# A change to a kernel

A Trainium2 kernel in raw Bass for eight cores. Each change is traced through the code before it is run; then its result is given, and at the end why.

## The inputs

From the reference program:

~~~python
D_MODEL = 2048
BATCH = 2
SEQ = 8192
DEPTH = 1
CHUNK = 128
A_HEADS = 8
A_WIDTH = D_MODEL
A_HEAD_DIM = A_WIDTH // A_HEADS
B_WIDTH = D_MODEL
CONV_WIDTH = 3
N_BRANCH = 2
DN_ALPHA = (2.0 * DEPTH) ** 0.25
DN_BETA = (8.0 * DEPTH) ** -0.25
LN_EPS = 1e-5
IN_WIDTHS = (A_WIDTH, A_WIDTH, A_WIDTH, B_WIDTH, B_WIDTH, B_WIDTH, B_WIDTH, D_MODEL, D_MODEL)
IN_COLS = 3 * A_WIDTH + 4 * B_WIDTH + N_BRANCH * D_MODEL
def setup_inputs(seed: int = 0) -> dict:
    key = jax.random.key(seed)
    ks = jax.random.split(key, 16)
    nrm = jax.random.normal
    x = nrm(ks[0], (BATCH, SEQ, D_MODEL), jnp.float32)
    w_in = nrm(ks[1], (DEPTH, D_MODEL, IN_COLS), jnp.float32) * D_MODEL ** -0.5
    b_gate = 0.02 * nrm(ks[2], (DEPTH, N_BRANCH * D_MODEL), jnp.float32)
    ln_v_g = 1.0 + 0.02 * nrm(ks[3], (DEPTH, A_WIDTH), jnp.float32)
    ln_v_b = 0.02 * nrm(ks[4], (DEPTH, A_WIDTH), jnp.float32)
    w_s = nrm(ks[5], (DEPTH, A_HEADS, CHUNK, CHUNK), jnp.float32) * (0.5 * CHUNK ** -0.5)
    b_s = 1.0 + 0.02 * nrm(ks[6], (DEPTH, A_HEADS, CHUNK), jnp.float32)
    conv_w = nrm(ks[7], (DEPTH, CONV_WIDTH, B_WIDTH), jnp.float32) * CONV_WIDTH ** -0.5
    conv_b = 0.02 * nrm(ks[8], (DEPTH, B_WIDTH), jnp.float32)
    w_oa = nrm(ks[9], (DEPTH, A_WIDTH, D_MODEL), jnp.float32) * (A_WIDTH ** -0.5 * DN_BETA)
    w_ob = nrm(ks[10], (DEPTH, B_WIDTH, D_MODEL), jnp.float32) * (B_WIDTH ** -0.5 * DN_BETA)
    w_out = nrm(ks[11], (DEPTH, D_MODEL, D_MODEL), jnp.float32) * (D_MODEL ** -0.5 * DN_BETA)
    ln_g = 1.0 + 0.02 * nrm(ks[12], (DEPTH, D_MODEL), jnp.float32)
    ln_b = 0.02 * nrm(ks[13], (DEPTH, D_MODEL), jnp.float32)
    return {"x": x, "w_in": w_in, "b_gate": b_gate, "ln_v_g": ln_v_g, "ln_v_b": ln_v_b,
            "w_s": w_s, "b_s": b_s, "conv_w": conv_w, "conv_b": conv_b,
            "w_oa": w_oa, "w_ob": w_ob, "w_out": w_out, "ln_g": ln_g, "ln_b": ln_b}
~~~

## The kernel

This version passes the check below. Parts that the changes do not touch are left out, as marked.

~~~python
import numpy as np
import concourse.bass as bass
import concourse.mybir as mybir
from concourse.bass_utils import run_bass_kernel_spmd
F32 = mybir.dt.float32
BF16 = mybir.dt.bfloat16
U8 = mybir.dt.uint8
ALU = mybir.AluOpType
AF = mybir.ActivationFunctionType
N_CORES = 8
D = 2048
KC = D // 128
SEQ = 8192
TOK = 2048
HALO = 2
LN_EPS = 1e-5
DN_ALPHA = 2.0 ** 0.25
NV = 8
NSLAB = 8 + 64 + 32
NQ = 160
NCH = TOK // 128
TILES = ((1, 1), (1, 0), (0, 1), (0, 0))
def q_u(h, tp): return 4 * h + 2 * tp
def q_z(h, tp): return 4 * h + 2 * tp + 1
def q_b(j, m, tp): return 32 + 8 * j + 2 * m + tp
def q_g(s, tp): return 96 + 2 * s + tp if s < 13 else 122 + 3 * tp + s - 13
def q_o(tp, pr, b, r): return 128 + 16 * tp + 4 * pr + 2 * b + r
def w_uz(h, m): return NV + 2 * h + m
def w_b(j, m): return NV + 16 + 4 * j + m
def w_g(s): return NV + 48 + s
def w_o(q): return NV + 64 + q - 128
SLAB_OF = [0] * NQ
SIDE_OF = [0] * NQ
for _tp in range(2):
    for _h in range(8):
        for _m in range(2):
            SLAB_OF[q_u(_h, _tp) + _m] = w_uz(_h, _m)
            SIDE_OF[q_u(_h, _tp) + _m] = _tp
    for _j in range(8):
        for _m in range(4):
            SLAB_OF[q_b(_j, _m, _tp)] = w_b(_j, _m)
            SIDE_OF[q_b(_j, _m, _tp)] = _tp
    for _s in range(16):
        SLAB_OF[q_g(_s, _tp)] = w_g(_s)
        SIDE_OF[q_g(_s, _tp)] = _tp
    for _q in range(128 + 16 * _tp, 144 + 16 * _tp):
        SLAB_OF[_q] = w_o(_q)
        SIDE_OF[_q] = (_q // 2) % 2
FIRST_Q = {w: SLAB_OF.index(w) for w in range(NV, NSLAB)}
LAST_Q = {w: NQ - 1 - SLAB_OF[::-1].index(w) for w in range(NV, NSLAB)}
V_ITEMS = [[(0, 0), (0, 1), (1, 0), (1, 1), (0, 2), (0, 3), (1, 2), (1, 3)]] + [[divmod(i, 4) for i in range(8)]] * 15
def v_head(g, hh): return 2 * (g // 4) + hh
def v_done(h): return 8 * (4 * (h // 2) + 3) + (8 if h % 2 else 4)
def mx_tiles(h, tp): return [4 * (4 * (h // 2) + 2 * tp + t) + 2 * (h % 2) + dh for t in range(2) for dh in range(2)]
LOAD_AT = {w: LAST_Q[w - 3] + 1 if w - 3 >= NV else 0 for w in range(NV + 2, NSLAB)}
SUMS_AT = {w: LAST_Q[w - 2] + 1 if w - 2 >= NV else 0 for w in range(NV + 1, NSLAB)}
W_OWN = w_g(15)
SUMS_AT[W_OWN] = FIRST_Q[W_OWN] - 1
def sums_of(w): return 2 if w == W_OWN else w % 2
DG = [(c, n) for p in range(2) for c in range(4) for n in (2 * p, 2 * p + 1)]
DG += [(c, n) for c in range(4, NCH) for n in range(4)]
NXY = 6
def build_program():
    nc = bass.Bass("TRN2", target_bir_lowering=False)
    xT_d = nc.dram_tensor("xT", [16, 128, 2048], F32, kind="ExternalInput").ap()
    xh_d = nc.dram_tensor("xh", [128, 32], F32, kind="ExternalInput").ap()
    xtok_d = nc.dram_tensor("xtok", [TOK, D], F32, kind="ExternalInput").ap()
    w_v_d = nc.dram_tensor("w_v", [8, 128, 4096], F32, kind="ExternalInput").ap()
    w_q_d = nc.dram_tensor("w_q", [64, 128, 4096], F32, kind="ExternalInput").ap()
    w_o_d = nc.dram_tensor("w_o", [16, 128, 4096], F32, kind="ExternalInput").ap()
    w_out_d = nc.dram_tensor("w_out", [4, 128, 8192], F32, kind="ExternalInput").ap()
    wsT_d = nc.dram_tensor("wsT", [128, 8 * 128], F32, kind="ExternalInput").ap()
    bs_t = nc.dram_tensor("bs", [8, 128], F32, kind="ExternalInput")
    pp_d = nc.dram_tensor("pp", [128, 128], F32, kind="ExternalInput").ap()
    lng_t = nc.dram_tensor("lng", [1, D], F32, kind="ExternalInput")
    lnb_t = nc.dram_tensor("lnb", [1, D], F32, kind="ExternalInput")
    out_d = nc.dram_tensor("out", [TOK, D], F32, kind="ExternalOutput").ap()
    mx_d = nc.dram_tensor("mx_s", [16, 128, 4, 512], F32).ap()
    y_d = nc.dram_tensor("y_s", [4, 128, 7, 8, 512], BF16).ap()
    g_d = nc.dram_tensor("g_s", [32, 128, 4, 512], F32).ap()
    wo_s = nc.dram_tensor("wo_s", [16, 128, 4096], BF16).ap()
    wf_s = nc.dram_tensor("wf_s", [4, 128, 8192], BF16).ap()
    mg_d = nc.dram_tensor("mg_s", [4, 128, 16, 512], BF16).ap()
    XB = 57344
    RAW_O = 2 * XB
    R2_O = RAW_O + 3 * 8192
    T_O = R2_O + 32768
    PP_O = T_O + 36864
    ST_O = PP_O + 576
    XH_O = ST_O + 2048
    ARENA = XH_O + 64
    assert ARENA <= 212000, ARENA
    arena = nc.alloc_sbuf_tensor("arena", [128, ARENA], U8)
    ps = nc.alloc_psum_tensor("ps", [128, 8, 512], F32)
    def view(off, nbytes, dt, pattern=None, **kw):
        v = arena[:, off:off + nbytes].bitcast(dt)
        if pattern is not None:
            v = v.rearrange(pattern, **kw)
        return v
    XR = [[view(s * XB + b * 8192, 8192, BF16, "p (k t) -> p k t", k=8) for b in range(7)] for s in range(2)]
    XRX = [[view(s * XB + b * 8192, 8192, BF16, "p (h k t) -> p k h t", h=2, k=8) for b in range(7)] for s in range(2)]
    XRF = [[view(s * XB + b * 8192, 8192, BF16) for b in range(7)] for s in range(2)]
    XTRA = [[view(R2_O + s * 16384 + b * 8192, 8192, BF16) for b in range(2)] for s in range(2)]
    def xplain(tp, par, j):
        if par == j:
            return XRF[tp][par]
        return XTRA[tp][0] if par == 0 else XTRA[tp][1]
    RAW = [view(RAW_O + i * 8192, 8192, BF16) for i in range(3)]
    SUMS_O = (R2_O, R2_O + 10240, T_O + 26624)
    SUMS = [view(o, 10240, BF16, "p (s k c) -> p s k c", s=5, k=8) for o in SUMS_O]
    SUMF = [view(o, 10240, BF16, "p (s f) -> p s f", s=5) for o in SUMS_O]
    S2 = [view(R2_O + 20480 + i * 2048, 2048, F32) for i in range(2)]
    TE = view(R2_O + 24576, 2048, F32)
    GB = view(R2_O + 26624, 2048, F32)
    GV = [view(T_O + i * 1024, 1024, F32) for i in range(12)]
    VH = [view(T_O + 12288 + i * 512, 512, BF16) for i in range(16)]
    CC = view(T_O + 20480, 8192, F32, "p (k t) -> p k t", k=16)
    WSB = view(T_O + 28672, 2048, BF16, "p (h t) -> p h t", h=8)
    MX = [view(T_O + 30720 + i * 2048, 2048, F32) for i in range(3)]
    MXB = view(T_O, 8192, F32, "p (s t) -> p s t", s=4)
    UB = view(T_O + 12288, 8192, F32, "p (s t) -> p s t", s=4)
    YS = view(T_O + 20512, 9216, BF16, "p (s t) -> p s t", s=9)
    SZ = [view(T_O + 30720 + i * 2048, 2048, F32) for i in range(2)]
    HB = [view(T_O + i * 8200, 8200, F32) for i in range(2)]
    TMP = view(T_O + 16400, 4096, F32)
    HBH = view(T_O, 16400, F32, "p (c t) -> p c t", c=2)[:, :, 0:2]
    GT = [view(T_O + i * 8192, 8192, F32, "p (s t) -> p s t", s=4) for i in range(2)]
    OG = [[view(T_O + (1 - b) * 16384 + r * 8192, 8192, F32, "p (s t) -> p s t", s=4) for r in range(2)] for b in range(2)]
    MGT = [view(o, 4096, BF16, "p (c t f) -> p c t f", c=2, t=2) for o in (T_O + 32768, R2_O + 28672)]
    WO = [view((n // 2) * XB + (n % 2) * 16384, 16384, BF16, "p (k n) -> p k n", k=KC) for n in range(4)]
    WOF = [view((n // 2) * XB + (n % 2) * 16384, 16384, BF16) for n in range(4)]
    MGS = [view(s * XB + 32768, 16384, BF16, "p (k t) -> p k t", k=KC) for s in range(2)]
    XY = [view(RAW_O + i * 8192, 8192, F32) for i in (2, 0, 3, 1, 4, 5)]
    LNG = view(T_O, 8192, F32)
    LNB = view(T_O + 8192, 8192, F32)
    PP = view(PP_O, 512, F32)
    STAT = view(ST_O, 2048, F32)
    XHS = STAT[:, 160:164]
    XHALO = view(XH_O, 64, BF16, "p (k t) -> p k t", k=KC)
    S_WSF = view(16384, 4096, F32, "p (h t) -> p h t", h=8)
    S_WSF2 = view(16384, 4096, F32)
    S_BS = view(20480, 4096, F32, "p (h t) -> p h t", h=8)
    S_ONE = view(24576, 512, F32)
    NHALF = STAT[:, 128:136]
    EPS_AP = STAT[:, 144:145]
    def pp_lnvg(dc): return PP[:, dc:dc + 1]
    def pp_lnvb(dc): return PP[:, 16 + dc:16 + dc + 1]
    def pp_convw(k, g): return PP[:, 32 + k * 16 + g:32 + k * 16 + g + 1]
    def pp_convb(g): return PP[:, 80 + g:80 + g + 1]
    def pp_bgate(i): return PP[:, 96 + i:96 + i + 1]
    def mv_of(g): return STAT[:, 32 + (g % 2) * 16:48 + (g % 2) * 16].rearrange("p (c t) -> p c t", c=8)
    def rs_of(g): return STAT[:, 64 + (g % 2) * 16:72 + (g % 2) * 16]
    def ve_of(g): return STAT[:, 96 + (g % 2) * 16:104 + (g % 2) * 16]
    def last_blocks(): return [XY[(NCH - 1) % NXY][:, n * 512:(n + 1) * 512] for n in range(4)]
    def d_base(c): return 192 + (c % 6) * 48
    def b21(q): return ps[:, 4 * (q % 2), :]
    def b12(q): return ps[:, 4 * (q % 2) + 1, :]
    def b11(q): return ps[:, 4 * (q % 2) + 2, :]
    def b22(q): return ps[:, 4 * (q % 2) + 3, :]
    def bank(q, k): return (b22, b21, b12, b11)[k](q)
    def plain(w, i, j): return RAW[w % 3].rearrange("p (j i k c) -> p j i k c", j=2, i=2, k=8)[:, j, i]
    def plainf(w, i, j): return RAW[w % 3].rearrange("p (j i f) -> p j i f", j=2, i=2)[:, j, i]
    s_wc = nc.alloc_semaphore("s_wc")
    s_set = nc.alloc_semaphore("s_set")
    s_setp = nc.alloc_semaphore("s_setp")
    s_ones = nc.alloc_semaphore("s_ones")
    s_tri = nc.alloc_semaphore("s_tri")
    s_pp = nc.alloc_semaphore("s_pp")
    s_wsd = nc.alloc_semaphore("s_wsd")
    s_bsd = nc.alloc_semaphore("s_bsd")
    s_xh = nc.alloc_semaphore("s_xh")
    s_x = [nc.alloc_semaphore("s_x%d" % i) for i in range(8)]
    s_raw = [nc.alloc_semaphore("s_raw%d" % i) for i in range(3)]
    s_v = nc.alloc_semaphore("s_v")
    s_gv = nc.alloc_semaphore("s_gv")
    s_dv = nc.alloc_semaphore("s_dv")
    s_rs = nc.alloc_semaphore("s_rs")
    s_mp = nc.alloc_semaphore("s_mp")
    s_mx = nc.alloc_semaphore("s_mx")
    s_mxs = [nc.alloc_semaphore("s_mxs%d" % i) for i in range(3)]
    s_xs = nc.alloc_semaphore("s_xs")
    s_ws = nc.alloc_semaphore("s_ws")
    s_q = nc.alloc_semaphore("s_q")
    s_st = nc.alloc_semaphore("s_st")
    s_s2 = nc.alloc_semaphore("s_s2")
    s_con = nc.alloc_semaphore("s_con")
    s_mxl = nc.alloc_semaphore("s_mxl")
    s_um = nc.alloc_semaphore("s_um")
    s_y = nc.alloc_semaphore("s_y")
    s_yn = nc.alloc_semaphore("s_yn")
    s_ys = nc.alloc_semaphore("s_ys")
    s_hp = nc.alloc_semaphore("s_hp")
    s_ha = nc.alloc_semaphore("s_ha")
    s_hd = nc.alloc_semaphore("s_hd")
    s_tm = nc.alloc_semaphore("s_tm")
    s_cv = nc.alloc_semaphore("s_cv")
    s_gs = [nc.alloc_semaphore("s_gs%d" % i) for i in range(2)]
    s_yb = [[nc.alloc_semaphore("s_yb%d_%d" % (s, b)) for b in range(7)] for s in range(2)]
    s_og = [[[nc.alloc_semaphore("s_og%d_%d_%d" % (b, r, k)) for k in range(4)] for r in range(2)] for b in range(2)]
    s_mg = nc.alloc_semaphore("s_mg")
    s_ms = [[nc.alloc_semaphore("s_ms%d_%d" % (r, t)) for t in range(2)] for r in range(2)]
    s_wo = [nc.alloc_semaphore("s_wo%d" % i) for i in range(4)]
    s_ml = [nc.alloc_semaphore("s_ml%d" % i) for i in range(2)]
    s_ln = nc.alloc_semaphore("s_ln")
    s_xy = [nc.alloc_semaphore("s_xy%d" % i) for i in range(NXY)]
    s_d = nc.alloc_semaphore("s_d")
    s_res = nc.alloc_semaphore("s_res")
    s_bn = nc.alloc_semaphore("s_bn")
    s_ag = nc.alloc_semaphore("s_ag")
    s_sd = nc.alloc_semaphore("s_sd")
    s_rc = nc.alloc_semaphore("s_rc")
    s_nm = nc.alloc_semaphore("s_nm")
    s_lg = nc.alloc_semaphore("s_lg")
    s_lz = nc.alloc_semaphore("s_lz")
    s_lb = nc.alloc_semaphore("s_lb")
    s_out = [nc.alloc_semaphore("s_out%d" % i) for i in range(NXY)]
    def dv_st(g, c): return 25 * g + 2 * c + 1
    def dv_mv(g, c): return 25 * g + 2 * c + 2
    def dv_ve(g): return 25 * g + 17
    def dv_vh(g, c): return 25 * g + 18 + c
    def y_uz(h, tp): return 2 * h + tp
    def y_b(j, tp): return 16 + 2 * j + tp
    def run_pe(e):
        def raw(w):
            e.wait_ge(s_raw[w % 3], 16 * (w // 3 + 1))
        def product(out, lhs, rhs, more=False):
            for k in range(8):
                m = e.matmul(out, lhs[:, k], rhs[:, k], start=(k == 0 and not more), stop=(k == 7), skip_group_check=more)
            m.then_inc(s_q, 1)
        def v_group(g):
            tp, t = divmod(g % 4, 2)
            for i, (hh, c) in enumerate(V_ITEMS[g]):
                n = 8 * g + i
                h = v_head(g, hh)
                wv = RAW[h % 3].rearrange("p (k c) -> p k c", k=KC)
                if c == 0:
                    raw(h)
                if g < 4 and hh == 0 and c % 2 == 0:
                    e.wait_ge(s_x[2 * g + c // 2], 32)
                if n >= 4:
                    e.wait_ge(s_gv, n - 3)
                for k in range(KC):
                    xk = xplain(tp, k % 2, t).rearrange("p (h k t) -> p h k t", h=2, k=8)
                    m = e.matmul(ps[:, n % 4, 0:256], xk[:, c // 2, k // 2, (c % 2) * 128:(c % 2 + 1) * 128], wv[:, k, :],
                                 start=(k == 0), stop=(k == KC - 1))
                m.then_inc(s_v, 1)
        def mix(g):
            for i in range(4):
# ... lines 249 to 251 left out
                if g > 0:
                    e.wait_ge(s_mx, 4 * (g - 1) + i + 1)
                else:
                    e.wait_ge(s_set, 18)
                for c4 in range(4):
# ... lines 257 to 259 left out
        def halo_rows(q, w):
            for i in range(2):
                for k in range(KC):
                    m = e.matmul(b22(q)[:, 2 * i:2 * i + 2], plain(w, i, k % 2)[:, k // 2, :], XHALO[:, k, :], start=(k == 0), stop=(k == KC - 1))
            m.then_inc(s_hp, 1)
        def quad(q):
            w, s = SLAB_OF[q], SIDE_OF[q]
            j, ph = divmod(q - 32, 8)
            first_halo = 32 <= q < 96 and ph == 0
            second_halo = 32 <= q < 96 and ph == 2
            ysrc = 16 * ((q - 128) // 16 + 1) if q >= 128 else 0
            mov = XR[s] if q >= 128 else XRX[s]
            raw(w)
            e.wait_ge(s_ws, 5 * (w - NV) + 1)
            if q == 0:
                e.wait_ge(s_xs, 10)
            if first_halo or second_halo:
                if j == 0 and first_halo:
                    e.wait_ge(s_xh, 16)
                e.wait_ge(s_con, 4 * (q - 2) + 1)
                halo_rows(q, w)
            if q >= 2:
                e.wait_ge(s_con, 4 * (q - 2) + 2)
            else:
                e.wait_ge(s_gv, 125) if q == 0 else e.wait_ge(s_mx, 61)
            if ysrc:
                e.wait_ge(s_yb[s][0], ysrc)
            product(b21(q), SUMS[sums_of(w)][:, 1], mov[0])
            if q >= 2:
                e.wait_ge(s_con, 4 * (q - 2) + 3)
            else:
                e.wait_ge(s_gv, 126) if q == 0 else e.wait_ge(s_mx, 62)
            if ysrc:
                e.wait_ge(s_yb[s][3], ysrc)
            product(b12(q), plain(w, 0, 0), mov[3])
            if q >= 2:
                e.wait_ge(s_con, 4 * (q - 2) + 4)
            else:
                e.wait_ge(s_gv, 127) if q == 0 else e.wait_ge(s_mx, 63)
            if ysrc:
                e.wait_ge(s_yb[s][2], ysrc)
            e.wait_ge(s_ws, 5 * (w - NV) + 2)
            product(b11(q), SUMS[sums_of(w)][:, 0], mov[2])
            if q < 2:
                e.wait_ge(s_gv, 128) if q == 0 else e.wait_ge(s_mx, 64)
            if first_halo:
                e.wait_ge(s_ha, j + 1)
# ... lines 307 to 336 left out
        for q in range(1, NQ):
            quad(q)
        for dg, (c, n) in enumerate(DG):
            tb = c // 4
            if c == 0 or (c % 4 == 0 and n == 0):
                e.wait_ge(s_ml[tb % 2], 16 * (tb // 2 + 1))
                if c == 0:
                    e.wait_ge(s_wo[n], 16)
            if dg < 8:
                e.wait_ge(s_con, 4 * (159 if dg < 4 else 160))
            else:
                e.wait_ge(s_res, dg - 7)
            for k in range(KC):
# ... lines 350 to 352 left out
    def run_act(e):
        def second(q):
            e.wait_ge(s_q, 7 * q + 1)
            if q >= 2:
                e.wait_ge(s_st, 6 * (q - 2) + 1)
            e.activation(out=S2[q % 2], in_=b21(q), func=AF.Copy).then_inc(s_s2, 1)
        def tile_done(q, k):
            e.wait_ge(s_st, 6 * q + (3, 4, 5, 6)[k])
        def store_mg(u, r, t):
            tp, pr = divmod(u, 4)
            ee = 2 * pr + r
            e.wait_ge(s_mg, 4 * (2 * u + r) + (3 if t else 4))
            e.dma_start(out=mg_d[tp * 2 + t][:, 2 * ee:2 * ee + 2, :], in_=MGT[r][:, :, t, :]).then_inc(s_ms[r][t], 16)
        def last_tap(j, tp, c):
            cv = 2 * (2 * j + tp) + 1 - c
            e.wait_ge(s_con, 4 * q_b(j, 1, tp) + (2 if c else 4))
            e.wait_ge(s_cv, 2 * cv)
            e.activation(out=TMP, in_=HB[c][:, 2 + tp * 1024:1026 + tp * 1024], func=AF.Identity,
                         bias=pp_convb(2 * j + c), scale=pp_convw(2, 2 * j + c)).then_inc(s_tm, 1)
# ... lines 372 to 376 left out
        for h in range(8):
            for tp in range(2):
                n = y_uz(h, tp)
                q = q_u(h, tp)
                second(q)
                for k, (c, t) in enumerate(TILES):
                    tile_done(q, k)
                    if n > 0:
                        e.wait_ge(s_y, 4 * (n - 1) + k + 1)
                    else:
                        e.wait_ge(s_mp, 64)
                    e.activation(out=UB[:, 2 * c + t, :], in_=bank(q, k), func=AF.Gelu_apprx_tanh).then_inc(s_con, 1)
                q = q_z(h, tp)
                second(q)
                for k in range(4):
                    tile_done(q, k)
                    if 4 * n + k >= 2:
                        e.wait_ge(s_y, 4 * n + k - 1)
                    else:
                        for i in range(3):
                            e.wait_ge(s_mxs[i], 16 * len(range(i, 64, 3)))
                    e.activation(out=SZ[k % 2], in_=bank(q, k), func=AF.Silu).then_inc(s_con, 1)
        for j in range(8):
            for tp in range(2):
# ... lines 401 to 405 left out
                second(q)
                for k, (c, t) in enumerate(TILES):
                    tile_done(q, k)
                    e.wait_ge(s_y, 4 * y_b(j, 0))
# ... lines 410 to 423 left out
                second(q)
                for k in range(4):
                    tile_done(q, k)
                    e.wait_ge(s_y, 4 * n + k - 1)
                    e.activation(out=SZ[k % 2], in_=bank(q, k), func=AF.Silu).then_inc(s_con, 1)
        for q in range(96, 128):
            s = SLAB_OF[q] - w_g(0)
            i = q - 96
            second(q)
            for k, (c, t) in enumerate(TILES):
                tile_done(q, k)
                if k == 0:
                    e.wait_ge(s_y, 128)
                    e.wait_ge(s_gs[i % 2], 16 * (i // 2))
                e.activation(out=GT[i % 2][:, 2 * c + t, :], in_=bank(q, k), func=AF.Sigmoid,
                             bias=pp_bgate((s % 2) * 16 + (s // 2) * 2 + c)).then_inc(s_con, 1)
        for q in range(128, NQ):
            second(q)
            if q > 130 and (q - 1) // 2 % 2:
                u, r = (q - 129) // 4, (q - 1) % 2
                for t in (1, 0):
                    store_mg(u, r, t)
        for t in (1, 0):
            store_mg(7, 1, t)
        for c in range(NCH):
            so = d_base(c)
            e.wait_ge(s_ag, c + 1)
            if c >= 6:
                e.wait_ge(s_rc, 2 * (c - 6) + 1)
            e.activation(out=STAT[:, so + 28:so + 29], in_=STAT[:, so + 25:so + 26], func=AF.Sqrt, bias=EPS_AP).then_inc(s_sd, 1)
            e.wait_ge(s_rc, 2 * c + 2)
            for blk in [XY[c % NXY]] if c < NCH - 1 else last_blocks():
                e.activation(out=blk, in_=blk, func=AF.Identity, bias=STAT[:, so + 31:so + 32],
                             scale=STAT[:, so + 30:so + 31]).then_inc(s_nm, 1)
        for n in (1, 3):
            e.wait_ge(s_lz, n + 1)
            e.dma_start(out=out_d[(NCH - 1) * 128:, n * 512:(n + 1) * 512], in_=last_blocks()[n]).then_inc(s_out[(NCH - 1) % NXY], 16)
    def run_dve(e):
        def xsum(tp, b):
            i, j, op = {2: ((0, 0), (1, 1), ALU.add), 3: ((0, 1), (1, 1), ALU.subtract), 4: ((1, 0), (0, 0), ALU.subtract),
                        5: ((0, 0), (0, 1), ALU.add), 6: ((1, 0), (1, 1), ALU.add)}[b]
            for t in range(4):
                e.wait_ge(s_x[tp * 4 + t], 32)
            e.tensor_tensor(out=XRF[tp][b], in0=xplain(tp, *i), in1=xplain(tp, *j), op=op).then_inc(s_xs, 1)
        def wsum(w, i):
            k, (ai, aj), (bi, bj), op, used = ((1, (1, 0), (1, 1), ALU.add, 1), (0, (0, 0), (1, 1), ALU.add, 3),
                                               (3, (1, 0), (0, 0), ALU.subtract, 4), (2, (0, 0), (0, 1), ALU.add, 6),
                                               (4, (0, 1), (1, 1), ALU.subtract, 7))[i]
            if i == 0:
                e.wait_ge(s_raw[w % 3], 16 * (w // 3 + 1))
            if w == NV:
                e.wait_ge(s_v, 8 * 14)
            elif w == NV + 1:
                e.wait_ge(s_v, 128)
            elif w == W_OWN:
                e.wait_ge(s_ys, 16 * 32)
            else:
                e.wait_ge(s_q, 7 * LAST_Q[w - 2] + used)
            e.tensor_tensor(out=SUMF[sums_of(w)][:, k], in0=plainf(w, ai, aj), in1=plainf(w, bi, bj), op=op).then_inc(s_ws, 1)
        def begin(q):
            for w in range(NV + 1, NSLAB):
                if SUMS_AT[w] == q:
                    for i in range(5):
                        wsum(w, i)
        def t32(q):
            e.wait_ge(s_s2, q + 1)
            e.wait_ge(s_q, 7 * q + 2)
            e.tensor_tensor(out=TE, in0=b12(q), in1=S2[q % 2], op=ALU.subtract).then_inc(s_st, 1)
        def t321(q):
            e.wait_ge(s_st, 6 * q + 1)
            e.wait_ge(s_q, 7 * q + 3)
            e.tensor_tensor(out=TE, in0=TE, in1=b11(q), op=ALU.add).then_inc(s_st, 1)
        def d22(q):
            e.wait_ge(s_st, 6 * q + 2)
            e.wait_ge(s_q, 7 * q + 4)
            e.tensor_tensor(out=b22(q), in0=TE, in1=b22(q), op=ALU.add).then_inc(s_st, 1)
        def c22(q):
            t32(q)
            t321(q)
            d22(q)
        def g21(q):
            e.wait_ge(s_q, 7 * q + 5)
            e.tensor_tensor(out=GB, in0=TE, in1=b21(q), op=ALU.add).then_inc(s_st, 1)
        def g12(q):
            e.wait_ge(s_st, 6 * q + 4)
            e.wait_ge(s_q, 7 * q + 6)
            e.tensor_tensor(out=GB, in0=GB, in1=b12(q), op=ALU.subtract).then_inc(s_st, 1)
        def c11(q):
            e.wait_ge(s_st, 6 * q + 5)
            e.wait_ge(s_q, 7 * q + 7)
            e.tensor_tensor(out=b11(q), in0=GB, in1=b11(q), op=ALU.add).then_inc(s_st, 1)
        def mix_out(g, tiles):
            for i in tiles:
                n = 4 * g + i
                dc = 2 * v_head(g, i // 2) + i % 2
                e.wait_ge(s_mp, n + 1)
                if n >= 3:
                    e.wait_ge(s_mxs[n % 3], 16 * (n // 3))
                e.scalar_tensor_tensor(out=MX[n % 3].rearrange("p (c t) -> p c t", c=4),
                                       in0=ps[:, 4 + i, :].rearrange("p (c t) -> p c t", c=4), scalar=pp_lnvg(dc),
                                       in1=CC[:, dc, :].unsqueeze(1).broadcast_to([128, 4, 128]),
                                       op0=ALU.mult, op1=ALU.add).then_inc(s_mx, 1)
        def y_slot(k): return (1, 8, 7, 0)[k]
        def y_tile(n, k, qz, a):
            e.wait_ge(s_con, 4 * qz + k + 1)
            if k == 0 and n > 0:
                e.wait_ge(s_ys, 16 * n)
            e.tensor_tensor(out=YS[:, y_slot(k), :], in0=a, in1=SZ[k % 2], op=ALU.mult).then_inc(s_y, 1)
        def y_sums(n):
            e.wait_ge(s_y, 4 * n + 4)
            e.tensor_tensor(out=YS[:, 2, :], in0=YS[:, 0, :], in1=YS[:, 1, :], op=ALU.add).then_inc(s_yn, 1)
            e.tensor_tensor(out=YS[:, 3, :], in0=YS[:, 7, :], in1=YS[:, 1, :], op=ALU.subtract).then_inc(s_yn, 1)
            e.tensor_tensor(out=YS[:, 4, :], in0=YS[:, 8, :], in1=YS[:, 0, :], op=ALU.subtract).then_inc(s_yn, 1)
            e.tensor_tensor(out=YS[:, 5, :], in0=YS[:, 0, :], in1=YS[:, 7, :], op=ALU.add).then_inc(s_yn, 1)
            e.tensor_tensor(out=YS[:, 6, :], in0=YS[:, 8, :], in1=YS[:, 1, :], op=ALU.add).then_inc(s_yn, 1)
        def conv_of(j, tp, c): return 2 * (2 * j + tp) + 1 - c
        def conv1(j, tp, c):
            cv, o = conv_of(j, tp, c), tp * 1024
            e.wait_ge(s_tm, cv + 1)
            if tp == 0:
                e.wait_ge(s_hd, j + 1)
            e.scalar_tensor_tensor(out=TMP, in0=HB[c][:, o + 1:o + 1025], scalar=pp_convw(1, 2 * j + c), in1=TMP,
                                   op0=ALU.mult, op1=ALU.add).then_inc(s_cv, 1)
        def conv0(j, tp, c):
            cv, o = conv_of(j, tp, c), tp * 1024
            e.wait_ge(s_cv, 2 * cv + 1)
            e.scalar_tensor_tensor(out=HB[c][:, o:o + 1024], in0=HB[c][:, o:o + 1024], scalar=pp_convw(0, 2 * j + c), in1=TMP,
                                   op0=ALU.mult, op1=ALU.add).then_inc(s_cv, 1)
        e.memset(S_ONE, 1.0).then_inc(s_ones, 1)
        e.memset(NHALF, -0.5)
        e.memset(EPS_AP, LN_EPS).then_inc(s_set, 1)
        for g in range(16):
            MV, RS, VE = mv_of(g), rs_of(g), ve_of(g)
            for c in range(8):
                n = 8 * g + c
                st6 = STAT[:, (c % 2) * 16:(c % 2) * 16 + 6]
                e.wait_ge(s_gv, n + 1)
                e.bn_stats(out=st6, in_=GV[n % 12]).then_inc(s_dv, 1)
                e.wait_ge(s_dv, dv_st(g, c))
                e.bn_aggr(out=MV[:, c, :], in_=st6).then_inc(s_dv, 1)
            e.wait_ge(s_dv, dv_mv(g, 7))
            e.tensor_scalar(out=VE, in0=MV[:, :, 1], scalar1=LN_EPS, scalar2=None, op0=ALU.add).then_inc(s_dv, 1)
            if g > 0:
                mix_out(g - 1, (0, 1, 2))
            e.wait_ge(s_rs, g + 1)
            if g >= 2:
                e.wait_ge(s_mp, 4 * (g - 1))
            for c, (hh, c4) in enumerate(V_ITEMS[g]):
                e.tensor_scalar(out=VH[(g % 2) * 8 + hh * 4 + c4], in0=GV[(8 * g + c) % 12], scalar1=MV[:, c, 0:1], scalar2=RS[:, c:c + 1],
                                op0=ALU.subtract, op1=ALU.mult).then_inc(s_dv, 1)
            if g > 0:
                mix_out(g - 1, (3,))
            if g == 0:
# ... lines 577 to 581 left out
                for dc in range(16):
                    h = dc // 2
                    e.scalar_tensor_tensor(out=CC[:, dc, :], in0=ps[:, 4 + h // 4, (h % 4) * 128:(h % 4 + 1) * 128], scalar=pp_lnvb(dc),
                                           in1=S_BS[:, h, :], op0=ALU.mult, op1=ALU.add).then_inc(s_set, 1)
                e.wait_ge(s_set, 18)
            if 3 <= g <= 12:
# ... lines 588 to 591 left out
        for h in range(8):
            for tp in range(2):
# ... lines 594 to 610 left out
                g21(q)
                for k, (c, t) in enumerate(TILES):
                    e.wait_ge(s_um, 4 * n + k + 1)
                    y_tile(n, k, q, UB[:, 2 * c + t, :])
                    if k == 0:
                        g12(q)
                    elif k == 1:
                        c11(q)
                y_sums(n)
        def h_tile(j, tp, k):
            c, t = TILES[k]
            q = q_b(j, 1, tp)
            hb = HB[c][:, 2 + tp * 1024 + t * 512:514 + tp * 1024 + t * 512]
            if k == 0:
                e.wait_ge(s_con, 4 * q_b(j, 0, tp) + 4)
            e.wait_ge(s_st, 6 * q + 3 + k)
            e.tensor_tensor(out=hb, in0=hb, in1=bank(q, k), op=ALU.mult).then_inc(s_con, 1)
        def bb_tile(j, tp, k):
            c, t = TILES[k]
            q = q_b(j, 2, tp)
            cvt = HB[c][:, tp * 1024 + t * 512:512 + tp * 1024 + t * 512]
            e.wait_ge(s_st, 6 * q + 3 + k)
            e.wait_ge(s_cv, 4 * (2 * j + tp) + (2 if c else 4))
            e.tensor_tensor(out=cvt, in0=cvt, in1=bank(q, k), op=ALU.mult).then_inc(s_con, 1)
        def yb_tile(j, tp, k):
            c, t = TILES[k]
            e.wait_ge(s_con, 4 * q_b(j, 2, tp) + k + 1)
            y_tile(y_b(j, tp), k, q_b(j, 3, tp), HB[c][:, tp * 1024 + t * 512:512 + tp * 1024 + t * 512])
        for j in range(8):
# ... lines 640 to 661 left out
            e.tensor_tensor(out=HBH, in0=XHS.rearrange("p (c t) -> p c t", c=2),
                            in1=b22(q)[:, 0:4].rearrange("p (c t) -> p c t", c=2), op=ALU.mult).then_inc(s_hd, 1)
            t32(q)
            t321(q)
# ... lines 666 to 748 left out
        for q in range(128, NQ):
            u, b, r = (q - 128) // 4, (q // 2) % 2, q % 2
            begin(q)
            c22(q)
            for k, (c, t) in enumerate(TILES):
                if k == 1:
                    g21(q)
                elif k == 2:
                    g12(q)
                elif k == 3:
                    c11(q)
                e.wait_ge(s_st, 6 * q + 3 + k)
                e.wait_ge(s_og[b][r][k], 16 * (u + 1))
                og = OG[b][r][:, 2 * c + t, :]
                e.tensor_tensor(out=og, in0=og, in1=bank(q, k), op=ALU.mult).then_inc(s_con, 1)
        def scale_shift(c):
            so = d_base(c)
            e.wait_ge(s_sd, c + 1)
            e.reciprocal(out=STAT[:, so + 30:so + 31], in_=STAT[:, so + 28:so + 29]).then_inc(s_rc, 1)
            e.wait_ge(s_rc, 2 * c + 1)
            e.scalar_tensor_tensor(out=STAT[:, so + 31:so + 32], in0=STAT[:, so + 24:so + 25], scalar=-1.0,
                                   in1=STAT[:, so + 30:so + 31], op0=ALU.mult, op1=ALU.mult).then_inc(s_rc, 1)
        def gain(c):
            if c == 0:
                e.wait_ge(s_ln, 32)
            e.wait_ge(s_nm, c + 1)
            e.tensor_tensor(out=XY[c % NXY], in0=XY[c % NXY], in1=LNG, op=ALU.mult).then_inc(s_lg, 1)
        closed = []
        for dg, (c, n) in enumerate(DG):
            so = d_base(c)
            blk = XY[c % NXY][:, n * 512:(n + 1) * 512]
            e.wait_ge(s_xy[c % NXY], 16 * (c // NXY + 1))
            e.wait_ge(s_d, dg + 1)
            e.scalar_tensor_tensor(out=blk, in0=blk, scalar=float(DN_ALPHA), in1=ps[:, dg % 8, :], op0=ALU.mult,
                                   op1=ALU.add).then_inc(s_res, 1)
            e.wait_ge(s_res, dg + 1)
            if c >= 6 and n == 0:
                e.wait_ge(s_nm, c - 5)
            e.bn_stats(out=STAT[:, so + n * 6:so + (n + 1) * 6], in_=blk).then_inc(s_bn, 1)
            if closed and n in (0, 2) and closed[-1][1] == 0:
                scale_shift(closed[-1][0])
                closed[-1][1] = 1
            elif closed and n in (1, 3) and closed[-1][1] == 1:
                gain(closed[-1][0])
                closed[-1][1] = 2
            if n == 3:
                e.wait_ge(s_bn, dg + 1)
                e.bn_aggr(out=STAT[:, so + 24:so + 26], in_=STAT[:, so:so + 24]).then_inc(s_ag, 1)
                closed.append([c, 0])
        scale_shift(NCH - 1)
        for n, blk in enumerate(last_blocks()):
            e.wait_ge(s_nm, NCH + n)
            e.tensor_tensor(out=blk, in0=blk, in1=LNG[:, n * 512:(n + 1) * 512], op=ALU.mult).then_inc(s_lg, 1)
            e.wait_ge(s_lg, NCH + n)
            e.tensor_tensor(out=blk, in0=blk, in1=LNB[:, n * 512:(n + 1) * 512], op=ALU.add).then_inc(s_lz, 1)
    def run_pool(e):
        def load_slab(w):
            if w == NV + 64:
                e.wait_ge(s_wc, 16 * 24)
            src = w_v_d[w] if w < NV else w_q_d[w - NV] if w < NV + 64 else wo_s[(w - NV - 64) % 16]
            e.dma_start(out=RAW[w % 3], in_=src).then_inc(s_raw[w % 3], 16)
        def load_x(tp, j, half):
            for par in range(2):
                dst = xplain(tp, par, j)[:, half * 2048:(half + 1) * 2048]
                src = xT_d[((tp * 2 + j) * 2 + half) * 2 + par]
                e.dma_start(out=dst, in_=src).then_inc(s_x[tp * 4 + j * 2 + half], 16)
        def begin(q):
            for w in range(NV + 2, NSLAB):
                if LOAD_AT[w] == q:
                    if w == NV + 2:
                        e.wait_ge(s_v, 128)
                    else:
                        e.wait_ge(s_q, 7 * (LAST_Q[w - 3] + 1))
                    load_slab(w)
        load_slab(0)
        load_x(0, 0, 0)
        load_slab(1)
        load_x(0, 0, 1)
        load_x(0, 1, 0)
        load_x(0, 1, 1)
        load_x(1, 0, 0)
        load_x(1, 0, 1)
        load_x(1, 1, 0)
        load_x(1, 1, 1)
        load_slab(2)
        e.dma_start(out=XHALO, in_=xh_d.rearrange("p (k t) -> p k t", k=KC)).then_inc(s_xh, 16)
# ... lines 835 to 844 left out
        for h in range(8):
            for tp in range(2):
# ... lines 847 to 849 left out
                e.wait_ge(s_mxl, 16 * (n + 1))
                for k, (c, t) in enumerate(TILES):
                    u = UB[:, 2 * c + t, :]
                    e.wait_ge(s_con, 4 * q + k + 1)
                    e.tensor_tensor(out=u, in0=u, in1=MXB[:, 2 * c + t, :], op=ALU.mult).then_inc(s_um, 1)
                begin(q + 1)
        for q in range(32, 128):
            begin(q)
            if 34 <= q < 82 and q % 2 == 0:
                i = (q - 34) // 2
                e.wait_ge(s_q, 7 * q)
                if i < 16:
                    e.dma_start(out=wo_s[i], in_=w_o_d[i]).then_inc(s_wc, 16)
                else:
                    n, half = divmod(i - 16, 2)
                    e.dma_start(out=wf_s[n][:, half * 4096:(half + 1) * 4096],
                                in_=w_out_d[n][:, half * 4096:(half + 1) * 4096]).then_inc(s_wc, 16)
        for q in range(128, NQ):
            u, b, r = (q - 128) // 4, (q // 2) % 2, q % 2
            begin(q)
            if q == 158:
                e.wait_ge(s_q, 7 * 158)
                for n in range(2):
                    e.dma_start(out=WOF[n], in_=wf_s[n]).then_inc(s_wo[n], 16)
            if b == 1:
                for k, (c, t) in enumerate(TILES):
                    e.wait_ge(s_con, 4 * q + k + 1)
                    if k < 2 and u > 0:
                        e.wait_ge(s_ms[r][t], 16 * u)
                    e.tensor_tensor(out=MGT[r][:, c, t, :], in0=OG[0][r][:, 2 * c + t, :], in1=OG[1][r][:, 2 * c + t, :],
                                    op=ALU.add).then_inc(s_mg, 1)
        e.wait_ge(s_q, 7 * NQ)
        for n in range(2, 4):
            e.dma_start(out=WOF[n], in_=wf_s[n]).then_inc(s_wo[n], 16)
        e.wait_ge(s_ln, 32)
        for c in range(NCH - 1):
            e.wait_ge(s_lg, c + 1)
            e.tensor_tensor(out=XY[c % NXY], in0=XY[c % NXY], in1=LNB, op=ALU.add).then_inc(s_lb, 1)
    def run_sp(e):
        e.dma_start(out=PP, in_=pp_d).then_inc(s_pp, 16)
        e.wait_ge(s_x[0], 32)
        e.dma_start(out=S_WSF, in_=wsT_d.rearrange("p (h t) -> p h t", h=8)).then_inc(s_wsd, 16)
        e.dma_start(out=S_BS, in_=bass.AP(bs_t, 0, [[0, 128], [128, 8], [1, 128]])).then_inc(s_bsd, 16)
        def store_mx(g):
            tp, t = divmod(g % 4, 2)
            for i in range(4):
                n = 4 * g + i
                e.wait_ge(s_mx, n + 1)
                e.dma_start(out=mx_d[y_uz(v_head(g, i // 2), tp)][:, 2 * (i % 2) + t, :], in_=MX[n % 3]).then_inc(s_mxs[n % 3], 16)
        def load_mx(n):
            h, tp = divmod(n, 2)
            for i in mx_tiles(h, tp):
                e.wait_ge(s_mxs[i % 3], 16 * (i // 3 + 1))
            if n > 0:
                e.wait_ge(s_um, 4 * n)
            else:
                e.wait_ge(s_dv, dv_vh(15, 7))
            e.dma_start(out=MXB, in_=mx_d[n]).then_inc(s_mxl, 16)
        def store_y(n):
            e.wait_ge(s_yn, 5 * (n + 1))
            br, m = divmod(n, 16)
            i, tp = divmod(m, 2)
            e.dma_start(out=y_d[br * 2 + tp][:, :, i, :], in_=YS[:, 0:7, :]).then_inc(s_ys, 16)
        def gate_at(w, ee, tp): return q_g(2 * ee + w, tp) - 96
        Y_ORDER = (0, 3, 2, 5, 4, 1, 6)
        def load_y(br, tp, q, at):
            b = Y_ORDER[at]
            e.wait_ge(s_ys, 16 * (16 * br + 14 + tp + 1))
            e.wait_ge(s_q, 7 * q + at + 1)
            e.dma_start(out=XR[br][b], in_=y_d[br * 2 + tp][:, b]).then_inc(s_yb[br][b], 16)
        def load_og(b, r, k, u):
            tp, pr = divmod(u, 4)
            c, t = TILES[k]
            i = gate_at(b, 2 * pr + r, tp)
            e.wait_ge(s_gs[i % 2], 16 * (i // 2 + 1))
            e.dma_start(out=OG[b][r][:, 2 * c + t], in_=g_d[i][:, 2 * c + t]).then_inc(s_og[b][r][k], 16)
        def load_xy(c):
            e.dma_start(out=XY[c % NXY], in_=xtok_d[c * 128:(c + 1) * 128, :]).then_inc(s_xy[c % NXY], 16)
        for g in range(15):
            store_mx(g)
# ... lines 930 to 963 left out
        for u in range(8):
# ... lines 965 to 977 left out
            for r in range(2):
                for k in range(4):
                    e.wait_ge(s_mg, 4 * (2 * u + r) + k + 1)
                    load_og(0, r, k, u + 1)
                if u == 3 and r == 0:
                    load_y(1, 1, 143, 0)
                    load_y(1, 1, 143, 1)
                elif u == 3:
                    for at in range(2, 7):
                        load_y(1, 1, 143, at)
                    for k in range(4):
                        load_og(1, 0, k, 4)
                if u != 3 or r == 1:
                    for k in range(4):
                        load_og(1, r, k, u + 1)
        e.wait_ge(s_q, 7 * NQ)
        load_xy(3)
        for r in range(2):
            e.wait_ge(s_ms[r][1], 16 * 4)
        e.dma_start(out=MGS[1], in_=mg_d[1]).then_inc(s_ml[1], 16)
        e.wait_ge(s_st, 6 * NQ)
        load_xy(4)
        load_xy(5)
        for r in range(2):
            for t in range(2):
                e.wait_ge(s_ms[r][t], 16 * 8)
        e.dma_start(out=LNG, in_=bass.AP(lng_t, 0, [[0, 128], [1, D]])).then_inc(s_ln, 16)
        e.dma_start(out=LNB, in_=bass.AP(lnb_t, 0, [[0, 128], [1, D]])).then_inc(s_ln, 16)
        for c in range(NCH - 1):
            e.wait_ge(s_lb, c + 1)
            e.dma_start(out=out_d[c * 128:(c + 1) * 128, :], in_=XY[c % NXY]).then_inc(s_out[c % NXY], 16)
            if c + NXY < NCH:
                e.wait_ge(s_out[c % NXY], 16 * (c // NXY + 1))
                load_xy(c + NXY)
            if c in (4, 8):
                tb = c // 4 + 1
                e.wait_ge(s_d, 4 * c)
                e.dma_start(out=MGS[tb % 2], in_=mg_d[tb]).then_inc(s_ml[tb % 2], 16)
        for n in (0, 2):
            e.wait_ge(s_lz, n + 1)
            e.dma_start(out=out_d[(NCH - 1) * 128:, n * 512:(n + 1) * 512], in_=last_blocks()[n]).then_inc(s_out[(NCH - 1) % NXY], 16)
        for i in range(NXY):
            e.wait_ge(s_out[i], 16 * (len(range(i, NCH, NXY)) + (3 if i == (NCH - 1) % NXY else 0)))
    with nc.Block() as block:
        @block.tensor
        def _(e):
            run_pe(e)
        @block.scalar
        def _(e):
            run_act(e)
        @block.vector
        def _(e):
            run_dve(e)
        @block.gpsimd
        def _(e):
            run_pool(e)
        @block.sync
        def _(e):
            run_sp(e)
    return nc
_NC_CACHE = {}
def _get_program():
    if "nc" not in _NC_CACHE:
        _NC_CACHE["nc"] = build_program()
    return _NC_CACHE["nc"]
def _prepare(x, w_in, b_gate, ln_v_g, ln_v_b, w_s, b_s, conv_w, conv_b, w_oa, w_ob, w_out, ln_g, ln_b,
             cores=range(N_CORES)):
    x = np.asarray(x, dtype=np.float32)
    f = lambda a: np.ascontiguousarray(np.asarray(a, dtype=np.float32))
    w_in0 = f(w_in[0])
    w_v = f(w_in0[:, D:2 * D].reshape(16, 128, 8, 256).transpose(2, 1, 0, 3)).reshape(8, 128, 4096)
    def quad_slabs(w):
        return w.reshape(8, 2, 128, -1, 2, 128).transpose(3, 2, 1, 4, 0, 5).reshape(-1, 128, 4096)
# ... lines 1051 to 1084 left out
def kernel(x, w_in, b_gate, ln_v_g, ln_v_b, w_s, b_s, conv_w, conv_b, w_oa, w_ob, w_out, ln_g, ln_b):
    in_maps = _prepare(x, w_in, b_gate, ln_v_g, ln_v_b, w_s, b_s, conv_w, conv_b, w_oa, w_ob, w_out, ln_g, ln_b)
    nc = _get_program()
    res = run_bass_kernel_spmd(nc, in_maps, core_ids=list(range(N_CORES)))
    out = np.empty((2, SEQ, D), np.float32)
    for c in range(N_CORES):
        b = c // (SEQ // TOK)
        s0 = (c % (SEQ // TOK)) * TOK
        out[b, s0:s0 + TOK, :] = res.results[c]["out"]
    return out
~~~

## The check

Each version is built for the chip and then run in the instruction-level simulator with its race detector on. The run must end, and the outputs must be finite and agree with the reference within bounds. A version can fail by a data race, a semaphore race, a deadlock, NaN or inf, wrong values, a read of memory that it has not written, or a refusal by the build. The simulator fills memory that was never written with NaN and refuses most reads of bytes that still belong to an earlier tile.

## Change 1, to the kernel above

~~~diff
--- before.py
+++ after.py
@@ -57,7 +57,7 @@
 W_OWN = w_g(15)
 SUMS_AT[W_OWN] = FIRST_Q[W_OWN] - 1
 def sums_of(w): return 2 if w == W_OWN else w % 2
-DG = [(c, n) for p in range(2) for c in range(4) for n in (2 * p, 2 * p + 1)]
+DG = [(c, n) for n in range(4) for c in range(4)]
 DG += [(c, n) for c in range(4, NCH) for n in range(4)]
 NXY = 6
 def build_program():
@@ -211,7 +211,9 @@
     s_rc = nc.alloc_semaphore("s_rc")
     s_nm = nc.alloc_semaphore("s_nm")
     s_lg = nc.alloc_semaphore("s_lg")
-    s_lz = nc.alloc_semaphore("s_lz")
+    s_lz = [nc.alloc_semaphore("s_lz%d" % n) for n in range(4)]
+    s_lm = nc.alloc_semaphore("s_lm")
+    s_lq = nc.alloc_semaphore("s_lq")
     s_lb = nc.alloc_semaphore("s_lb")
     s_out = [nc.alloc_semaphore("s_out%d" % i) for i in range(NXY)]
     def dv_st(g, c): return 25 * g + 2 * c + 1
@@ -452,11 +454,11 @@
                 e.wait_ge(s_rc, 2 * (c - 6) + 1)
             e.activation(out=STAT[:, so + 28:so + 29], in_=STAT[:, so + 25:so + 26], func=AF.Sqrt, bias=EPS_AP).then_inc(s_sd, 1)
             e.wait_ge(s_rc, 2 * c + 2)
-            for blk in [XY[c % NXY]] if c < NCH - 1 else last_blocks():
+            for blk in [XY[c % NXY]] if c < NCH - 1 else last_blocks()[3:1:-1]:
                 e.activation(out=blk, in_=blk, func=AF.Identity, bias=STAT[:, so + 31:so + 32],
                              scale=STAT[:, so + 30:so + 31]).then_inc(s_nm, 1)
-        for n in (1, 3):
-            e.wait_ge(s_lz, n + 1)
+        for n in (1, 2):
+            e.wait_ge(s_lz[n], 1)
             e.dma_start(out=out_d[(NCH - 1) * 128:, n * 512:(n + 1) * 512], in_=last_blocks()[n]).then_inc(s_out[(NCH - 1) % NXY], 16)
     def run_dve(e):
         def xsum(tp, b):
@@ -796,11 +798,19 @@
                 e.bn_aggr(out=STAT[:, so + 24:so + 26], in_=STAT[:, so:so + 24]).then_inc(s_ag, 1)
                 closed.append([c, 0])
         scale_shift(NCH - 1)
-        for n, blk in enumerate(last_blocks()):
-            e.wait_ge(s_nm, NCH + n)
-            e.tensor_tensor(out=blk, in0=blk, in1=LNG[:, n * 512:(n + 1) * 512], op=ALU.mult).then_inc(s_lg, 1)
-            e.wait_ge(s_lg, NCH + n)
-            e.tensor_tensor(out=blk, in0=blk, in1=LNB[:, n * 512:(n + 1) * 512], op=ALU.add).then_inc(s_lz, 1)
+        so = d_base(NCH - 1)
+        e.wait_ge(s_rc, 2 * NCH)
+        for n, blk in enumerate(last_blocks()[:2]):
+            e.scalar_tensor_tensor(out=blk, in0=blk, scalar=STAT[:, so + 24:so + 25], in1=LNG[:, n * 512:(n + 1) * 512],
+                                   op0=ALU.subtract, op1=ALU.mult).then_inc(s_lm, 1)
+            e.wait_ge(s_lm, n + 1)
+            e.scalar_tensor_tensor(out=blk, in0=blk, scalar=STAT[:, so + 30:so + 31], in1=LNB[:, n * 512:(n + 1) * 512],
+                                   op0=ALU.mult, op1=ALU.add).then_inc(s_lz[n], 1)
+        blk = last_blocks()[2]
+        e.wait_ge(s_nm, NCH + 1)
+        e.tensor_tensor(out=blk, in0=blk, in1=LNG[:, 1024:1536], op=ALU.mult).then_inc(s_lm, 1)
+        e.wait_ge(s_lm, 3)
+        e.tensor_tensor(out=blk, in0=blk, in1=LNB[:, 1024:1536], op=ALU.add).then_inc(s_lz[2], 1)
     def run_pool(e):
         def load_slab(w):
             if w == NV + 64:
@@ -885,6 +895,11 @@
         for c in range(NCH - 1):
             e.wait_ge(s_lg, c + 1)
             e.tensor_tensor(out=XY[c % NXY], in0=XY[c % NXY], in1=LNB, op=ALU.add).then_inc(s_lb, 1)
+        blk = last_blocks()[3]
+        e.wait_ge(s_nm, NCH)
+        e.tensor_tensor(out=blk, in0=blk, in1=LNG[:, 1536:2048], op=ALU.mult).then_inc(s_lq, 1)
+        e.wait_ge(s_lq, 1)
+        e.tensor_tensor(out=blk, in0=blk, in1=LNB[:, 1536:2048], op=ALU.add).then_inc(s_lz[3], 1)
     def run_sp(e):
         e.dma_start(out=PP, in_=pp_d).then_inc(s_pp, 16)
         e.wait_ge(s_x[0], 32)
@@ -1013,8 +1028,8 @@
                 tb = c // 4 + 1
                 e.wait_ge(s_d, 4 * c)
                 e.dma_start(out=MGS[tb % 2], in_=mg_d[tb]).then_inc(s_ml[tb % 2], 16)
-        for n in (0, 2):
-            e.wait_ge(s_lz, n + 1)
+        for n in (0, 3):
+            e.wait_ge(s_lz[n], 1)
             e.dma_start(out=out_d[(NCH - 1) * 128:, n * 512:(n + 1) * 512], in_=last_blocks()[n]).then_inc(s_out[(NCH - 1) % NXY], 16)
         for i in range(NXY):
             e.wait_ge(s_out[i], 16 * (len(range(i, NCH, NXY)) + (3 if i == (NCH - 1) % NXY else 0)))
~~~

### Trace

1. The hunks in order.
 - `DG`: the first 16 output tiles change from pairs of column blocks per chunk to `n` outer, `c` inner. This touches PSUM banks `dg % 8`, `s_d`, `s_res`, `s_bn`, `s_ag` and the `closed` list.
 - Semaphores: `s_lz` becomes a list of four; `s_lm` and `s_lq` are new.
 - `run_act`: for c = 15 only blocks 3 and 2 are normalised; stores of blocks 1 and 2 wait on `s_lz[n]`.
 - `run_dve`: blocks 0 and 1 of the last chunk get two fused operations; block 2 gets gain and shift.
 - `run_pool`: block 3 gets gain and shift.
 - `run_sp`: stores of blocks 0 and 3.

2. The new `DG` by hand: dg 0..3 = (0,0),(1,0),(2,0),(3,0); dg 4..7 = n 1; dg 8..11 = n 2; dg 12..15 = (0,3),(1,3),(2,3),(3,3); dg 16 = (4,0), dg 17 = (4,1), dg 19 = (4,3). All sixteen pairs appear once, so the length is still 64, and dg = 4c + n from c = 4 on.

3. PE side of the reorder. Can a matmul group run before its weights or bank are ready? At dg 0 the condition `c == 0` waits `s_ml[0]` at 16 and `s_wo[0]`; at dg 4, 8 and 12 it waits `s_wo[1]`, `s_wo[2]`, `s_wo[3]`. Since n is outer, each weight slab is waited for at its first use. Banks: dg 0..3 use banks 0..3, those of q = 158, behind `s_con >= 636`; dg 4..7 use banks 4..7, those of q = 159, behind `s_con >= 640`. From dg 8, `s_res >= dg - 7` means the same bank's previous reader has finished. The matmul lines of this loop are partly left out, but these printed waits hold.

4. XY arrival. Chunk 3 is now needed at dg 3 rather than dg 6. `load_xy(3)` sits after `e.wait_ge(s_q, 7 * NQ)`, which the PE reaches before any dg. SP's later `load_xy(4)` waits `s_st >= 6 * NQ`, all produced before the DVE's output loop. Neither wait needs a later dg. The loads of chunks 0 to 2 are among lines left out; nothing is inferred about them.

5. The DVE loop's `closed` bookkeeping, which the diff does not alter. Does it still serve every chunk? Its printed tests are `closed and n in (0, 2) and closed[-1][1] == 0` for `scale_shift`, and `n in (1, 3) and closed[-1][1] == 1` for `gain`, followed by an append when `n == 3`. Only the last entry is ever examined.

 Old order: (0,3) appends chunk 0, then (1,2) runs `scale_shift(0)`, (1,3) runs `gain(0)` and appends chunk 1, and so on. Each chunk had an n 2 and an n 3 step before the next one closed.

 New order:
 - dg 0..11: `closed` is empty.
 - dg 12, (0,3): still empty at the test; append [0,0].
 - dg 13, (1,3): n = 3 fails the first test; the second needs state 1 and the state is 0; append [1,0].
 - dg 14, (2,3): the same; append [2,0].
 - dg 15, (3,3): the same; append [3,0].
 - dg 16, (4,0): `closed[-1]` is [3,0], so `scale_shift(3)` is emitted.
 - dg 17, (4,1): `gain(3)`.

 `scale_shift(0)`, `scale_shift(1)` and `scale_shift(2)`, and the matching gains, are never emitted. This is fixed at trace time, in Python, so it holds on every schedule.

6. What the other side waits for. ACT runs c from 0: `e.wait_ge(s_ag, 1)` is met at dg 12, the Sqrt increments `s_sd` to 1, then `e.wait_ge(s_rc, 2 * c + 2)` requires `s_rc >= 2`. `s_rc` is incremented only in `scale_shift`, twice a call. The first call on the DVE is `scale_shift(3)`, whose first line is `e.wait_ge(s_sd, c + 1)`, that is `s_sd >= 4`.

 `s_sd` has one incrementing line, the ACT Sqrt, once per c. To reach 4 the ACT must pass c = 0, which needs `s_rc >= 2`. So the DVE stops at dg 16 with `s_sd` = 1 and the ACT stops with `s_rc` = 0. Each waits for the other.

7. Could another increment break the cycle? The closing `scale_shift(NCH - 1)` lies behind the stopped call in the DVE's own stream, and each engine, per the Trainium skill's architecture page, follows its own instruction stream and meets the others only through semaphores. Pool waits `s_lg >= 1`, which comes from `gain`, also behind it. SP waits `s_lb >= 1` from Pool. PE runs ahead only until `s_res >= dg - 7`: at (4,0) the DVE increments `s_res` to 17 before the stopped call, so PE can issue through dg 24 and then needs 18, unless another printed wait stops it sooner. Nothing frees the pair.

8. The tail, briefly. `last_blocks()[3:1:-1]` yields blocks 3 then 2, so `s_nm` reaches 16 for block 3 and 17 for block 2; Pool waits `NCH` and DVE waits `NCH + 1`, which agree. Blocks 0 and 1 compute (x − mean)·LNG, then times rstd plus LNB, reading STAT columns 24 and 30 after `s_rc >= 2 * NCH`; algebraically the same result. Scalars are [128,1] fp32 in SBUF and Pool touches only SBUF, so the operands are legal. The stores split 1 and 2 to ACT, 0 and 3 to SP, four in all, and `s_out[3]` still expects 3 + 3 = 6 completions: chunks 3 and 9 plus four blocks. No fault in this part.

9. Anything earlier than the stop? In dg 0..15, `bn_stats` writes `so + n * 6` in four separate 48-column slots for chunks 0 to 3. `bn_aggr` waits `s_bn >= dg + 1`, and every earlier statistic of that chunk was issued ahead of it on the DVE with its own increment. XY blocks are written and read behind `s_res >= dg + 1`. This earlier stretch brings no race.

10. Weighing: the tail rewrite holds together, but the new tile order closes four chunks in consecutive n = 3 steps while the bookkeeping serves only the newest. The ACT at chunk 0 and the DVE at `scale_shift(3)` then wait on each other under every schedule. The forecast is a deadlock just after dg 16's statistics, before any output row is stored.

Verdict before the run: it deadlocks (chance of passing: 2 in 100).

### Result

The version deadlocked.

~~~text
DeadlockException: Deadlock detected!
simulate(): machine quiescent with 5 timeline(s) still parked — deadlock:
  Core 0: DVE waits for ACT, ACT waits for DVE.
  Core 0: DVE is stuck at I-23936 (EventSemaphore, just before kernel.py:769): s_sd (Sem199) is 1 and must be >= 4. ACT I-17530 (Activation, kernel.py:455) would add 1, but comes 3 instructions after I-17527, where ACT is stuck; 14 more instructions would add to it.
  Core 0: ACT is stuck at I-17527 (EventSemaphore, just before kernel.py:458): s_rc (Sem200) is 0 and must be >= 2. DVE I-23937 (Reciprocal, kernel.py:769) would add 1, but comes 1 instruction after I-23936, where DVE is stuck; 25 more instructions would add to it.
  Core 0: SP is stuck at I-25720 (EventSemaphore, just before kernel.py:1023): s_lb (Sem209) is 0 and must be >= 1. PL I-24907 (TensorTensor, kernel.py:897) would add 1, but comes 1 instruction after I-24906, where PL is stuck; 14 more instructions would add to it.
  Core 0: PE is stuck at I-14732 (EventSemaphore, just before kernel.py:352): s_res (Sem196) is 17 and must be >= 18. DVE I-23942 (TensorScalarPtr, kernel.py:784) would add 1, but comes 6 instructions after I-23936, where DVE is stuck; 46 more instructions would add to it.
  Core 0: PL is stuck at I-24906 (EventSemaphore, just before kernel.py:897): s_lg (Sem202) is 0 and must be >= 1. DVE I-23946 (TensorTensor, kernel.py:777) would add 1, but comes 10 instructions after I-23936, where DVE is stuck; 11 more instructions would add to it.
~~~

## Trying a fix

Steps 5 and 6 found it: DVE is stuck needing `s_sd` 4 with 1 present, ACT needing `s_rc` 2 with 0. `closed[-1]` makes `scale_shift(3)` the first call. The repair must serve every closed chunk, oldest first, which ACT's order and the cumulative counts require.

~~~diff
--- before.py
+++ after.py
@@ -788,10 +788,10 @@
                 e.wait_ge(s_nm, c - 5)
             e.bn_stats(out=STAT[:, so + n * 6:so + (n + 1) * 6], in_=blk).then_inc(s_bn, 1)
-            if closed and n in (0, 2) and closed[-1][1] == 0:
-                scale_shift(closed[-1][0])
-                closed[-1][1] = 1
-            elif closed and n in (1, 3) and closed[-1][1] == 1:
-                gain(closed[-1][0])
-                closed[-1][1] = 2
+            if closed and n in (0, 2) and closed[0][1] == 0:
+                scale_shift(closed[0][0])
+                closed[0][1] = 1
+            elif closed and n in (1, 3) and closed[0][1] == 1:
+                gain(closed[0][0])
+                closed.pop(0)
             if n == 3:
                 e.wait_ge(s_bn, dg + 1)
~~~

The queue emits `scale_shift(0)` at dg 16 and `gain(0)` at dg 17, then two chunks per four tiles until chunk 5's gain at dg 27. Chunk 6, due at dg 24, needs only chunk 0's gain and store before it. By (15,1) chunk 14 is served, and the tail serves 15. The new risk is the delayed reuse of XY and STAT slots; their printed waits still hold. A fault hidden in the tail remains possible. Chance of passing: 93 in 100.

The patched version passed the check.

The run confirms that chunks 0 to 15 are now served and that the tail ends; the patched version was not run on a chip. The patch cures the fault and keeps the new `DG`. Its kept tests on `n` leave dg 13 to 15 serving nothing, although chunk 0 closed at dg 12. One phrase is too narrow: "needs only chunk 0's gain and store". Pool's `LNB` add lies between them, and `load_xy(6)` follows the store.

## Why change 1 failed

The rule comes from the code: a semaphore wait needs an increment that can be reached while it waits, and counted waits such as `s_sd` >= c + 1 need the chunks in order. Before the change the paired order protected the lines: (1,2) and (1,3) served chunk 0 before chunk 1 was appended. The Trainium skill's page on debugging hangs lists unsatisfiable semaphore waits as a cause of hangs, so a chip would hang too (not run).

The trace in hindsight. The forecast was right. Steps 5 and 6 decided it, and both hold. Step 7's PE stop also agrees: dg 24 needs `s_res` at 17 and dg 25 needs 18. Step 9's last reason is worded too widely: the residual add writes its XY block behind `s_xy` and `s_d` and is itself what raises `s_res`, so only the `bn_stats` read is behind `s_res >= dg + 1`.

Steps 3 and 4 touched left-out lines and said so; the cause does not rest on them. The message confirms that dg 0 to 16 finished their residual adds. It does not settle step 8's reading of the tail, which the failing run never reached; the patched version, which leaves the tail alone, supports it in the simulator.

To carry over. When a tile order changes, replay the consumer's trace-time bookkeeping over the new order and confirm that every closed item still gets its follow-up instructions, in the order in which the other engine's counted waits expect them.
